# A change to a kernel

A Trainium2 kernel in raw Bass. Each change is traced through the code before it is run; then its result is given, and at the end why.

## The inputs

From the reference program:

~~~python
D_MODEL = 1024
BATCH = 1
SEQ = 512
DEPTH = 1
FOX_HEADS = 8
FOX_HEAD_DIM = 64
FOX_WIDTH = FOX_HEADS * FOX_HEAD_DIM
DIFF_HEADS = 4
DIFF_QK_DIM = 64
DIFF_V_DIM = 2 * DIFF_QK_DIM
DIFF_WIDTH = DIFF_HEADS * DIFF_V_DIM
BRANCH_WIDTH = 512
N_BRANCHES = 2
BLOCK_Q = 128
ROPE_THETA = 10000.0
NORM_EPS = 1e-6
SUBLN_EPS = 1e-5
SPLIT_SIZES = [
    FOX_WIDTH,
    FOX_WIDTH,
    FOX_WIDTH,
    FOX_HEADS,
    FOX_WIDTH,
    DIFF_HEADS * 2 * DIFF_QK_DIM,
    DIFF_HEADS * 2 * DIFF_QK_DIM,
    DIFF_WIDTH,
    DIFF_WIDTH,
    N_BRANCHES * D_MODEL,
]
N_IN = sum(SPLIT_SIZES)
SPLIT_POINTS = [int(v) for v in np.cumsum(SPLIT_SIZES)[:-1]]
MEM_LEN = 256
A_HEADS = 8
A_HEAD_DIM = 64
A_WIDTH = A_HEADS * A_HEAD_DIM
MOBA_BLOCK = 256
MOBA_TOPK = 3
Q_BLOCK = 128
G_HEADS = 4
G_WIDTH = D_MODEL - A_WIDTH
G_HEAD_V = G_WIDTH // G_HEADS
G_KEY_WIDTH = G_WIDTH // 2
G_HEAD_K = G_KEY_WIDTH // G_HEADS
G_GATE_RANK = 16
G_GATE_NORM = 16.0
G_CHUNK = 64
X_HEADS = 4
def setup_inputs(seed=0):
    out = dict(first_inputs(seed))
    for name, value in second_inputs(seed + 1).items():
        if name != "x":
            out[name + "_2"] = value
    return out
def setup_inputs(seed=0):
    import zlib
    import numpy as np
    out = dict(_drawn_inputs(seed))
    spreads = {}
    factors = {'b_gate_2': 3.925,
     'g_norm_2': 4.151,
     'norm_xattn_2': 8.0,
     'norm_mem_2': 8.0,
     'norm_mlp_2': 6.568}
    for name, (base, spread) in spreads.items():
        noise = np.random.default_rng([zlib.crc32(name.encode()), seed]).standard_normal(out[name].shape)
        drawn = base * np.exp(spread * noise) if base else spread * noise
        out[name] = __import__('jax').numpy.asarray(drawn.astype(out[name].dtype))
    for name, factor in factors.items():
        out[name] = (out[name] * factor).astype(out[name].dtype)
    return out
~~~

## The kernel

This version passes the check below. Parts that the changes do not touch are left out, as marked.

~~~python
from contextlib import ExitStack
import math
import numpy as np
import concourse.bass as bass
from concourse import mybir
F32 = mybir.dt.float32
F32R = mybir.dt.float32r
BF16 = mybir.dt.bfloat16
I32 = mybir.dt.int32
ALU = mybir.AluOpType
ACT = mybir.ActivationFunctionType
AX = mybir.AxisListType.X
P = 128
T = 512
NT = T // P
D = 1024
KT = D // P
MEM = 256
HD = 64
FF_CHUNKS = 4
# ... lines 21 to 28 left out
BIAS_COLS = 384
LEVELS = [64, 32, 16, 8, 4, 2, 1]
HALF = 1024
SLOTS = 4
# ... lines 33 to 35 left out
class Plan:
    def __init__(self):
        self.halves, self.groups = {}, {}
        self.half_name, self.half_last_step = [], []
        self.group_step, self.kind, self.act_n, self.dve_n = [], [], [], []
        self.steps = 0
    def half(self, name, n=1):
# ... lines 43 to 55 left out
    def t_halves(self, name, kind, n=1):
        for _ in range(n):
            self.group(name, kind)
            self.half(name)
    def m_quarters(self, name, kind, pairs=1, tiles=NT):
        for _ in range(pairs):
            for _ in range(3):
                self.steps += 1
                self.half(name)
            self.group(name, kind, tiles)
            self.half(name)
# ... lines 67 to 70 left out
    def attention(self, name, kind, tiles, per_head, filling):
        for m in range(tiles + 5):
            if fill_ends(filling, m) is not None:
                at = filling_at(filling, m)
                phase, groups = FILLING[filling][at.unit][0], FILLING[filling][at.unit][4]
# ... lines 76 to 82 left out
FILLING = {"fox": [("qa", 2, 0, 4, 2), ("ka", 2, 8, 4, 2), ("za", 0, 16, 5, 4)],
# ... lines 84 to 90 left out
        self.unit, self.group, self.part, self.place = unit, group, part, place
def filling_at(attention, m):
    place = 0
    for u, (_, _, first, span, groups) in enumerate(FILLING[attention]):
        if first <= m < first + groups * span:
            group, part = divmod(m - first, span)
# ... lines 97 to 111 left out
def make_plan():
# ... lines 113 to 123 left out
    for _ in range(4):
        p.t_halves("gates", "A", 4)
        for _ in range(2):
            p.group("gates", "D", 2)
            p.half("gates")
    p.m_quarters("out1", "AD", 2)
# ... lines 130 to 137 stand in the diff
        p.group("levels", "D", 4)
        if lev % 2 == 1:
            p.t_halves("rg", "A")
    p.group("gla_pv", "A", 4)
    p.group("gnorm", "A", 4)
# ... lines 143 to 156 left out
PLAN = make_plan()
S0 = {"fox": 0, "diff": 32, "moba": 64, "x": 96}
R0 = {"norm1": 0, "fox": 8, "diff": 40, "mix": 56, "moba": 64, "mem": 96, "nx": 100, "x": 108, "nmlp": 124}
# ... lines 160 to 162 left out
N0 = {"norm1": 0, "mix": 4, "mem": 8, "nx": 10, "nmlp": 14, "final": 18, "post": 22}
def shape_constants():
    half = HD // 2
# ... lines 166 to 173 left out
    one_hot = (np.arange(32)[:, None] == bucket[None, :]).astype(np.float32)
# ... lines 175 to 179 left out
    def __init__(self, half=0, step=0, act=0, dve=0):
        self.half, self.step, self.act, self.dve = half, step, act, dve
HERE = Offsets()
def gate_offsets(i):
    return Offsets(half=i * 12, step=i * 16, act=i * 8, dve=i * 8)
def mlp_offsets(i):
    return Offsets(half=i * 16, step=i * 22, act=i * 8, dve=i * 16)
def two_blocks_kernel(nc, a, out):
# ... lines 188 to 199 left out
    G, K_, ST, AN, DN = PLAN.groups, PLAN.kind, PLAN.group_step, PLAN.act_n, PLAN.dve_n
    U, LAST = PLAN.halves, PLAN.half_last_step
    with ExitStack() as ctx:
        def region(*sets):
# ... lines 204 to 211 left out
            ctx.enter_context(nc.sbuf_tensor(f"region_of_{sets[0][0][0]}", [P, (size + 31) // 32 * 8], F32))
            return made
        def sb(name, shape, dt):
            return ctx.enter_context(nc.sbuf_tensor(name, shape, dt))
        def sem(name):
            return ctx.enter_context(nc.semaphore(name))
        w_raw = [sb(f"w_raw{i}", [P, HALF], F32) for i in range(2)]
        w_hi = [sb(f"w_hi{i}", [P, HALF], F32R) for i in range(SLOTS)]
        w_lo = [sb(f"w_lo{i}", [P, HALF], F32R) for i in range(SLOTS)]
        B = {}
# ... lines 222 to 257 left out
        ident = sb("ident", [P, P], F32)
        flip = sb("flip", [P, P], F32R)
        ones = sb("ones", [P, P], F32)
        bias_c = sb("bias_c", [P, 256], F32R)
        ident_b = sb("ident_b", [P, P], BF16)
# ... lines 263 to 265 left out
        b_forget = sb("b_forget", [P, 1], F32)
        g_subln = sb("g_subln", [P, 1], F32)
        b_gate = sb("b_gate", [P, 2], F32)
        g_gain = sb("g_gain", [P, 1], F32)
        rp_table = sb("rp_table", [P, 8], F32)
# ... lines 271 to 282 left out
        lin = ctx.enter_context(nc.psum_tensor("lin", [P, 4, T], F32))
        sc = ctx.enter_context(nc.psum_tensor("sc", [P, 2, T], F32))
        tr = ctx.enter_context(nc.psum_tensor("tr", [P, 2, T], F32))
        w_loaded = [sem(f"w_loaded{i}") for i in range(2)]
# ... lines 287 to 293 stand in the diff
        consts_made = sem("consts_made")
        small_in = sem("small_in")
        x_in_s = [sem(f"x_in{t}") for t in range(NT)]
        sq_done = sem("sq_done")
        var_done = sem("var_done")
        rstd_done = sem("rstd_done")
# ... lines 300 to 302 left out
        tr_lo = sem("tr_lo")
# ... lines 304 to 313 left out
        small_in2 = sem("small_in2")
        gain_in = [sem(f"gain_in{i}") for i in range(6)]
# ... lines 316 to 343 left out
        gla_in = sem("gla_in")
# ... lines 345 to 354 left out
        u_lo_s = sem("u_lo_s")
        final_ready = sem("final_ready")
        out_done = sem("out_done")
        def as_f32(ap):
            return ap.bitcast(F32)
        def blocks(buf, slot, i):
            base = buf[:, slot, P * i:P * i + P]
            return bass.AP(base.tensor, base.offset, [list(base.ap[0]), [PT_STRIDE, i + 1], [1, P]])
        def diagonal(buf, slot):
            return buf[:, slot, :].rearrange("p (a b) -> p a b", b=P)[:, 0:13:4, :]
# ... lines 365 to 370 stand in the diff
            return w[r:r + 256, c:c + T].rearrange("(k p) n -> p k n", p=P)
        def source(name, n):
            if name in ("fa", "qa", "ka", "za", "qb", "kb", "zb"):
                return t_source(w_in, C1[name] + P * n)
            if name in ("glr", "qg", "kg", "rg", "qa2", "ka2"):
                return t_source(w_in_2, C2["glr" if name == "glr" else name[0:2]] + P * n)
            if name in ("kx", "xq"):
                return t_source(w_xkv if name == "kx" else w_xq, P * n)
            if name in ("out2g", "out2"):
                return m_source(w_out_2, (T if name == "out2g" else 0) + 256 * (n % 2), T * (n // 2))
            if name in ("xo_a", "xo_b"):
                return m_source(w_xo, (0 if name == "xo_a" else T) + 256 * (n % 2), T * (n // 2))
            w, c0 = {"va": (w_in, C1["va"]), "vb": (w_in, C1["vb"]), "out1": (w_out, 0), "vg": (w_in_2, C2["vg"]),
                     "va2": (w_in_2, C2["va"]), "vx": (w_xkv, D)}[name]
            return m_source(w, 256 * (n % 4), c0 + T * (n // 4))
# ... lines 386 to 395 stand in the diff
        assert gate_offsets(1).half % SLOTS == 0 and mlp_offsets(1).half % SLOTS == 0
        block = ctx.enter_context(nc.Block())
        @block.sync
        def _(sp):
            def load_half(u, src, off=None):
                if u >= 2:
                    split_done(sp, u - 2, off or HERE)
                if off is not None:
                    sp.sem_inc(w_slot_free, 1)
                k, n = src.shape[1], src.shape[2]
                dst = w_raw[u % 2][:, :].rearrange("p (k n) -> p k n", k=k)
# ... lines 407 to 413 stand in the diff
                for c in range(2):
                    for n, w, c0 in ((0, w_in, C1["gA"]), (1, w_in, C1["gB"]), (2, w_branch, 0)):
                        for h in range(2):
                            cols = bass.ds(i * 512 + (c0 + 256 * c + P * h), P)
                            load_half(U["gates"][6 * c + 2 * n + h], w[:, cols].rearrange("(k p) n -> p k n", p=P), off)
            for u in range(U["out1"][0], U["mlp"][0]):
                load_half(u, source(*PLAN.half_name[u]))
            with sp.Fori(0, FF_CHUNKS) as i:
# ... lines 422 to 425 left out
                for j in range(2):
                    for q in range(4):
                        rows = bass.ds(i * D + 256 * q, 256)
                        src = w_down[rows, T * j:T * j + T].rearrange("(k p) n -> p k n", p=P)
                        load_half(U["mlp"][8 + 4 * j + q], src, off)
            for t in range(NT):
                sp.wait_ge(final_ready, t + 1)
                sp.dma_start(x_out[:, t, :], B["x_res"][:, t, :]).then_inc(out_done, 16)
            sp.wait_ge(out_done, 16 * NT)
            sp.wait_ge(x1_parked, 16 * NT)
            sp.wait_ge(beta_out, 32)
        @block.gpsimd
        def _(pool):
            own = [0]
            def link(ins):
                own[0] += 1
                ins.then_inc(pool_self, 1)
                pool.wait_ge(pool_self, own[0])
            def root(n):
                pool.wait_ge(var_done, n + 1)
                pool.tensor_tensor(rstd[:, n:n + 1], var[:, n:n + 1], minus_half[:, :], ALU.pow)\
                    .then_inc(rstd_done, 1)
# ... lines 448 to 454 stand in the diff
            for buf, sign, base in ((ident[:, :], -1, 0), (flip[:, :], 1, 1 - P), (ident_b[:, :], -1, 0)):
                link(pool.affine_select(out=buf, in_=as_f32(buf) if buf.dtype == F32R else buf, compare_op=ALU.not_equal, fill=1.0,
                                        base=base, pattern=[[sign, P]], channel_multiplier=1))
            pool.affine_select(out=future_b[:, :], in_=future_b[:, :], compare_op=ALU.is_ge, fill=FAR, base=0,
# ... lines 459 to 474 stand in the diff
                    own, other = 64 * head, 64 - 64 * head
                    pool.tensor_copy(B["k_hh"][other:other + 64, 2 * c + head, :],
                                     B["k_hh"][own:own + 64, 2 * c + head, :]).then_inc(k_twice, 1)
# ... lines 478 to 491 left out
            for c in range(8):
# ... lines 493 to 496 left out
                pool.tensor_tensor(t_b, t_b, B["rope_s"][:, :], ALU.mult).then_inc(rot_mul, 1)
# ... lines 498 to 515 left out
            pool.wait_ge(lin_step, ST[G["out1"][7]])
# ... lines 517 to 519 left out
            pool.wait_ge(tr_done, R0["mix"] + 8)
# ... lines 521 to 523 left out
            pool.wait_ge(lin_step, ST[G["gla_pv"][3]])
# ... lines 525 to 539 left out
        def _(pe):
            def bank(g, cols=T):
                return lin[:, g % 4, 0:cols]
            def claim(g, off=HERE):
                k = g - 4
                if k < 0:
                    return
                if "D" in K_[k]:
                    pe.wait_ge(dve_evac, DN[k] + off.dve)
                else:
                    pe.wait_ge(act_evac, AN[k] + off.act)
            def three(o, lh, ll, rh, rl, start, stop):
                pe.matmul(o, lh, rh, start=start, stop=False)
                pe.matmul(o, lh, rl, start=False, stop=False)
                return pe.matmul(o, ll, rh, start=False, stop=stop)
            def slots(u, k):
                return (b[u % SLOTS][:, :].rearrange("p (k n) -> p k n", k=k) for b in (w_hi, w_lo))
            def t_product(name, n, k0, k1, rh, rl, off=HERE, cols=T):
                g, u = G[name][n], U[name][n]
                if k0 == 0:
                    claim(g, off)
                    split_done(pe, u, off)
                wh, wl = slots(u, KT)
                for k in range(k0, k1):
                    mm = three(bank(g, cols), wh[:, k, :], wl[:, k, :], rh[:, k, 0:cols], rl[:, k, 0:cols],
# ... lines 565 to 570 stand in the diff
                    pe.wait_ge(dve_evac, DN[G["subln"][3]] - 3 + first + off.dve)
                else:
                    claim(g, off)
                split_done(pe, u, off)
                wh, wl = slots(u, KT)
                for k in range(KT):
                    mm = three(bank(g), wh[:, k, :], wl[:, k, :], hh[:, k, :], hl[:, k, :], k == 0, k == KT - 1)
                mm.then_inc(lin_step, 1)
            def m_product(name, n, k0, k1, lh, ll, first_k=0, ready=lambda k: None):
# ... lines 580 to 582 left out
                for k in range(k0, k1):
                    if k % 2 == 0:
                        split_done(pe, u + k // 2)
                    wh, wl = slots(u + k // 2, 2)
                    ready(k)
                    f = first_k + k
                    mm = three(bank(g), lh[:, f, c], ll[:, f, c], wh[:, k % 2, :], wl[:, k % 2, :], k == 0, k == 3)
                if k1 == 4:
                    mm.then_inc(lin_step, 1)
            def t_groups(name, n0, n1, rh, rl, **kw):
                for n in range(n0, n1):
                    t_product(name, n, 0, KT, rh, rl, **kw)
            def branch_half(u, g, off):
                split_done(pe, u, off)
                wh, wl = slots(u, KT)
                for br in range(2):
                    claim(g + br, off)
                    pe.wait_ge(y_lo_s, 4 * br + 4)
                    for k in range(4 * br, 4 * br + 4):
                        mm = three(bank(g + br), wh[:, k, :], wl[:, k, :], B["y_hi"][:, k, :], B["y_lo"][:, k, :],
                                   k % 4 == 0, k % 4 == 3)
                    mm.then_inc(lin_step, 1)
            def m_quarters(name, u0, g0, lh, ll, off=HERE, tiles=NT, ready=lambda kh: None):
                u, g = U[name][u0], G[name][g0]
                for q in range(4):
                    if q % 2 == 0:
                        ready(q // 2)
                    split_done(pe, u + q, off)
                    wh, wl = slots(u + q, 2)
                    for t in range(tiles):
                        if q == 0:
                            claim(g + t, off)
                        for k in range(2):
                            c = slice(P * t, P * t + P)
                            f = 2 * q + k
                            mm = three(bank(g + t), lh[:, f, c], ll[:, f, c], wh[:, k, :], wl[:, k, :],
                                       f == 0, f == 7)
                        if q == 3 or t == tiles - 1:
                            mm.then_inc(lin_step, 1)
            def turn_tile(name, t, src):
                pe.wait_ge(h_ready, H0[name] + t + 1)
                for half in range(2):
                    r = R0[name] + 2 * t + half
                    if r >= 2:
                        pe.wait_ge(tr_lo, r - 1)
                    for b in range(4):
                        c = P * (4 * half + b)
                        mm = pe.transpose(tr[:, r % 2, P * b:P * b + P], src[:, c:c + P], ident[:, :])
                    mm.then_inc(tr_done, 1)
            def turn_probs(r, src, n):
                if r >= 2:
                    pe.wait_ge(tr_lo, r - 1)
                for j in range(n):
                    mm = pe.transpose(tr[:, r % 2, P * j:P * j + P], src(j), ident[:, :])
                mm.then_inc(tr_done, 1)
# ... lines 638 to 654 left out
            def stacked_values(g, g_v, r, h):
                claim(g)
                pe.wait_ge(dve_evac, DN[g_v])
                pe.wait_ge(tr_lo, r)
                for j in range(NT):
# ... lines 660 to 663 left out
                    mm = pe.matmul(o, v, B["pt_lo"][:, h % 2, c], start=False, stop=(j == NT - 1))
                mm.then_inc(lin_step, 1)
            def attention(name, tiles, scores, turn, values):
                for m in range(tiles + 5):
# ... lines 668 to 672 left out
                    if at is not None:
                        phase, n0, _, span, _ = FILLING[name][at.unit]
                        if phase == "out2g":
                            ready = (lambda k: pe.wait_ge(y_lo_s, 9 + k)) if at.place == 4 else (lambda k: None)
                            m_product(phase, n0 + at.group, 4 * at.part // span, 4 * (at.part + 1) // span,
                                      B["yg_hi"], B["yg_lo"], ready=ready)
                        elif phase == "xo_a":
                            if at.place == 4:
                                pe.wait_ge(dve_evac, DN[G["x_pv"][3]])
                            m_product(phase, n0 + at.group, 0, 4, hh, hl)
                        else:
                            t_product(phase, n0 + at.group, KT * at.part // span, KT * (at.part + 1) // span, hh, hl)
# ... lines 685 to 697 stand in the diff
            def fox_scores(m):
                h, i = m // 4, m % 4
                if i == 0:
                    heads_ready("qa", "ka", h, 0)
# ... lines 702 to 723 left out
            def diff_values(h):
                g = G["diff_pv"][h]
                claim(g)
                pe.wait_ge(tr_lo, R0["diff"] + 4 * h + 4)
                for j in range(NT):
                    c = slice(T * j, T * j + T - P * j)
                    v = B["v_hl"][:, j, :]
                    mm = three(lin[:, g % 4, P * j:T], v[:, P * h:P * h + P], v[:, T + P * h:T + P * h + P],
                               B["pt_hi"][:, h % 2, c], B["pt_lo"][:, h % 2, c], j == 0, j == NT - 1)
                mm.then_inc(lin_step, 1)
            attention("diff", 16, diff_scores, diff_turn, diff_values)
            for h in range(4):
# ... lines 736 to 738 left out
                pe.matmul(bank(g), ones[:, :], B["t_sq"][:, h % 2, :], start=True, stop=True).then_inc(lin_step, 1)
            with pe.Fori(0, 2) as it:
                off = gate_offsets(it)
                for c in range(2):
                    for n in range(4):
                        gate_group(U["gates"][6 * c + n], G["gates"][8 * c + n], n if c == 0 else None, off)
                    for n in range(2):
# ... lines 746 to 769 stand in the diff
                rows = slice(HD * (h % 2), HD * (h % 2) + HD)
                kd, kx, qe = B["g_kd"][rows, h // 2, :], B["g_kx"][rows, h // 2], B["g_qe"][rows, h // 2, :]
                own = [kd[:, P * j:P * j + P] for j in range(3)]
                for part, pairs in enumerate(([(own[0], 1), (kx[:, 0], 2), (kx[:, 1], 3)],
# ... lines 774 to 776 left out
                    for n, (key, i) in enumerate(pairs):
                        mm = pe.matmul(lin[:, g % 4, P * n:P * n + P], key, qe[:, P * i:P * i + P],
                                       start=True, stop=True)
                    mm.then_inc(lin_step, 1)
            for lev in range(len(LEVELS) + 1):
                for h in range(4):
# ... lines 783 to 790 left out
                    for t in range(NT):
                        c = slice(P * t, P * t + P)
                        mm = pe.matmul(lin[:, g % 4, c], key[:, c], query[:, c], start=True, stop=True)
                    mm.then_inc(lin_step, 1)
                if lev % 2 == 1:
                    t_product("rg", lev // 2, 0, KT, hh, hl)
            for h in range(4):
# ... lines 798 to 801 left out
                for j in range(NT):
                    mm = pe.matmul(lin[:, g % 4, P * j:T], B["g_v"][:, j, P * h:P * h + P],
                                   B["g_a"][:, h, T * j:T * j + T - P * j], start=(j == 0), stop=(j == NT - 1))
                mm.then_inc(lin_step, 1)
            for h in range(4):
# ... lines 807 to 809 left out
                pe.matmul(bank(g), ones[:, :], B["g_d"][:, 0, h % 2, :], start=True, stop=True).then_inc(lin_step, 1)
# ... lines 811 to 830 left out
            for n in range(8):
                m_product("out2", n, 0, 4, B["y_hi"], B["y_lo"],
                          ready=(lambda k: pe.wait_ge(y_lo_s, 13 + k)) if n == 0 else (lambda k: None))
# ... lines 834 to 836 left out
            pe.wait_ge(tr_lo, R0["mem"] + 4)
# ... lines 838 to 842 left out
            pe.wait_ge(tr_lo, R0["nx"] + 8)
            t_groups("xq", 0, 4, hh, hl)
            def x_scores(m):
# ... lines 846 to 850 left out
                for kk in range(2):
                    f = 2 * h + kk
                    c = slice(P * i, P * i + P)
                    mm = three(sc[:, s % 2, 0:MEM], B["xq_hi"][:, f, c], B["xq_lo"][:, f, c], B["xk_hi"][:, f, :],
                               B["xk_lo"][:, f, :], kk == 0, kk == 1)
                mm.then_inc(s_done, 1)
# ... lines 857 to 859 left out
            def x_values(h):
                pe.wait_ge(tr_lo, R0["x"] + 4 * h + 4)
                for dv in range(2):
                    g = G["x_pv"][2 * h + dv]
                    claim(g)
                    for j in range(2):
                        c = slice(256 * h + P * dv, 256 * h + P * dv + P)
                        k = slice(T * j, T * j + T)
                        mm = three(bank(g), B["xv_hi"][:, j, c], B["xv_lo"][:, j, c], B["xpt_hi"][:, h % 2, k],
                                   B["xpt_lo"][:, h % 2, k], j == 0, j == 1)
                    mm.then_inc(lin_step, 1)
            attention("x", 16, x_scores, x_turn, x_values)
# ... lines 872 to 886 stand in the diff
            def link(ins):
                own[0] += 1
                ins.then_inc(act_self, 1)
                act.wait_ge(act_self, own[0])
            def step(g, off=HERE):
                act.wait_ge(lin_step, ST[g] + off.step)
# ... lines 893 to 896 left out
            def split_hi(u, off=None):
                raw_ready(act, u, off)
                slot_free(act, u, off)
                act.activation(w_hi[u % SLOTS][:, :], w_raw[u % 2][:, :], ACT.Copy).then_inc(w_hi_s, 1)
            def next_hi(name, n, off=None):
                split_hi(U[name][n] + SLOTS, off)
            def load(dst, src, s):
                act.dma_start(dst, src).then_inc(s, 16)
# ... lines 905 to 912 stand in the diff
                act.activation(junk, x, ACT.Square, accum_out=sumsq[:, n, half:half + 1]).then_inc(sq_done, 1)
            def turned_hi(r, out):
                act.wait_ge(tr_done, r + 1)
                act.activation(out, tr[:, r % 2, :].rearrange("p (b c) -> p b c", b=4), ACT.Copy).then_inc(tr_hi, 1)
            def turned_tile_hi(name, t, buf):
# ... lines 918 to 959 left out
            def lower_half(g, tmp):
                act.activation(tmp, lin[64:128, g % 4, :], ACT.Copy).then_inc(act_evac, 1)
            def soft_log(x, t1, t2, done):
                link(act.activation(t1, x, ACT.Abs))
                link(act.activation(t2, t1, ACT.Exp, scale=-1.0))
                act.activation(t1, t2, ACT.Ln, bias=ones[0:t1.shape[0], 0:1]).then_inc(done, 1)
            def copy_lin(g, out, scale=1.0):
                step(g)
                act.activation(out, bank(g), ACT.Copy, scale=scale).then_inc(act_evac, 1)
            def head_roots(g0, y, sq, root, eps, free):
# ... lines 970 to 973 left out
                for h in range(4):
                    step(g0 + h)
                    if h >= 2:
# ... lines 977 to 1000 stand in the diff
            soft_log(B["y_0"][0:8, 0, :], B["y_0"][0:8, 1, :], B["y_0"][0:8, 2, :], fa_ln)
            next_hi("fa", 0)
            def queries_hi(name, c):
# ... lines 1004 to 1025 left out
            def causal_exps(name, r0):
                def f(m):
                    i, n = m % 4, P * (m % 4 + 1)
                    if m >= 4:
                        act.wait_ge(tr_done, R0[name] + m - 3)
# ... lines 1031 to 1102 left out
            def split_y(n, k):
                if n < 8:
                    act.wait_ge((ya_gated, yb_gated)[k // 4], k % 4 + 1)
                src = B["y_0"][:, k, :] if k < 4 else B["y_1"][:, k - 4, :]
# ... lines 1107 to 1141 left out
            def out_tile(j, t):
# ... lines 1143 to 1145 left out
                act.activation(B["junk_y"][:, :], bank(g), ACT.Square,
                               accum_out=sumsq[:, N0["post"] + t, j:j + 1]).then_inc(act_evac, 1)
# ... lines 1148 to 1153 left out
            for n in range(NT + 4):
# ... lines 1155 to 1162 left out
                if 0 <= n - 2 < NT:
# ... lines 1164 to 1166 left out
                    act.dma_start(x1_dram[:, t, :], B["x_m"][:, t, :]).then_inc(x1_parked, 16)
                if 0 <= n - 4 < NT:
                    turned_tile_hi("mix", n - 4, B["h_hi"])
            act.wait_ge(beta_ready, 1)
            act.dma_start(bias_dram[0:8, :], as_f32(B["beta_hi"][0:8, :])).then_inc(beta_out, 16)
            act.dma_start(bias_dram[8:16, :], as_f32(B["beta_lo"][0:8, :])).then_inc(beta_out, 16)
            act.wait_ge(beta_out, 32)
            with nc.allow_non_contiguous_dma(reason="overlapping rows: entry (p, c) is distance entry 1 + p + c"):
                first = 0
                for place in bias_places:
                    n = place.shape[1] // 256
                    src = bass.AP(bias_dram.tensor, first * BIAS_COLS + 1, [[1, P], [BIAS_COLS, n], [1, 256]])
                    act.dma_start(as_f32(place).rearrange("p (h c) -> p h c", h=n), src).then_inc(bias_in, 16)
                    first += n
            step(G["glr"][0])
            act.activation(B["g_lr"][0:16, :], lin[0:16, G["glr"][0] % 4, :], ACT.Copy).then_inc(act_evac, 1)
            next_hi("glr", 0)
# ... lines 1184 to 1194 stand in the diff
                act.activation(d, d, ACT.Exp).then_inc(ge_done, 1)
            for n in range(2):
                act.wait_ge(gd_done, n + 1)
                act.activation(B["g_d"][:, n], B["g_d"][:, n], ACT.Exp).then_inc(ge_done, 1)
# ... lines 1199 to 1209 left out
            for h in range(4):
                g = G["cross"][2 * h]
                step(g)
                act.activation(B["g_a"][:, h, P:4 * P], lin[:, g % 4, 0:3 * P], ACT.Copy).then_inc(act_evac, 1)
# ... lines 1214 to 1341 left out
                    turned_tile_hi("nmlp", n - 2, B["h_hi"])
            def mlp_chunk(it, ahead):
                off = mlp_offsets(it)
                for c in range(8):
                    g = G["mlp"][c]
                    act.wait_ge(lin_step, ST[g] + off.step)
                    act.wait_ge(dve_evac, (DN[g - 2] if c >= 2 else DN[G["mlp"][0] - 1]) + off.dve)
                    act.activation(B["relu"][:, c % 2, :], bank(g), ACT.Relu).then_inc(act_evac, 1)
                    act.wait_ge(dve_evac, DN[g] + off.dve)
                    act.activation(B["u_hi"][:, c, :], B["u_f"][:, c % 2, :], ACT.Copy).then_inc(u_hi_s, 1)
# ... lines 1352 to 1361 left out
        def _(dve):
            own = [0]
            def link(ins):
                own[0] += 1
                ins.then_inc(dve_self, 1)
                dve.wait_ge(dve_self, own[0])
# ... lines 1368 to 1374 stand in the diff
            def bank(g, cols=T):
                return lin[:, g % 4, 0:cols]
            def after_scalar(g, off=HERE):
                dve.wait_ge(act_evac, AN[g] + off.act)
            def variance(n, halves=1, done=var_done):
                src = sumsq[:, n, 0:1]
                if halves == 2:
                    link(dve.tensor_tensor(src, src, sumsq[:, n, 1:2], ALU.add))
                dve.tensor_scalar(var[:, n:n + 1], src, 1.0 / D, EPS, ALU.mult, ALU.add).then_inc(done, 1)
            def normed(name, t, out, x, gain):
                if t >= 2:
                    dve.wait_ge(tr_done, R0[name] + 2 * (t - 1))
                dve.wait_ge(rstd_done, N0[name] + t + 1)
                n = N0[name] + t
                dve.scalar_tensor_tensor(out, x, rstd[:, n:n + 1], gain, ALU.mult, ALU.mult).then_inc(h_ready, 1)
            def turned_tile_lo(name, t, hi, lo):
                for half in range(2):
# ... lines 1392 to 1394 left out
                    dve.tensor_tensor(lo[:, k, c], tr[:, r % 2, :].rearrange("p (b c) -> p b c", b=4),
                                      as_f32(hi[:, k, c]), ALU.subtract).then_inc(tr_lo, 1)
# ... lines 1397 to 1415 left out
            def row_max(s, n):
                dve.wait_ge(s_done, s + 1)
                dve.reduce_max(neg_max[:, s:s + 1], sc[:, s % 2, 0:n], AX, negate=True).then_inc(s_max, 1)
# ... lines 1419 to 1453 left out
            def soft_sum(x, t1, done, ready):
                dve.wait_ge(done, ready)
                link(dve.scalar_tensor_tensor(x, x, 0.0, t1, ALU.min, ALU.subtract))
            def v_heads(name):
# ... lines 1458 to 1460 left out
                for t in range(NT):
                    after_scalar(g0 + t)
                    v = B["v_hl"][:, t, :].rearrange("p (h s d) -> p h s d", h=8, s=2)
                    dve.tensor_tensor(v[:, :, 1, :], bank(g0 + t).rearrange("p (h d) -> p h d", h=8),
                                      as_f32(v[:, :, 0, :]), ALU.subtract).then_inc(dve_evac, 1)
                next_lo(name, 3)
            def head_norms(g0, y, root):
                for h in range(4):
                    after_scalar(g0 + h)
                    link(dve.reciprocal(root[:, h % 2, :], root[:, h % 2, :]))
                    dve.tensor_tensor(y[:, h, :], y[:, h, :], root[:, h % 2, :], ALU.mult).then_inc(y_norm, 1)
            def split_y(n, k):
                src = B["y_0"][:, k, :] if k < 4 else B["y_1"][:, k - 4, :]
                dve.wait_ge(y_hi_s, n + 1)
                if 8 <= n < 12:
                    lo_part(B["yg_lo"][:, k - 4, :], src, B["yg_hi"][:, k - 4, :]).then_inc(y_lo_s, 1)
# ... lines 1477 to 1493 stand in the diff
            link(dve.tensor_scalar(g_subln[:, :], g_subln[:, :], 1.0 - LAM_INIT, None, ALU.mult))
            dve.wait_ge(small_in2, 16 * 4)
            pairs = B["lam_v"][:, :, :].rearrange("p (a b) d -> p a b d", b=2)
            link(dve.tensor_tensor(pairs[:, :, 0, :], pairs[:, :, 0, :], pairs[:, :, 1, :], ALU.mult))
# ... lines 1498 to 1505 left out
            dve.wait_ge(h_ready, H0["norm1"] + 4)
            dve.memset(f_one, 1.0)
            dve.tensor_scalar(fx, lin[0:8, g % 4, :], b_forget[0:8, :], None, ALU.add).then_inc(dve_evac, 1)
# ... lines 1509 to 1534 left out
            for c in range(4):
                y = B["y_0"][:, c, :]
                dve.tensor_tensor(y, y, B["y_1"][:, c, :], ALU.mult).then_inc(ya_gated, 1)
# ... lines 1538 to 1601 left out
            with dve.Fori(0, 2) as it:
                off = gate_offsets(it)
                for c in range(2):
                    for n in range(4):
                        next_lo("gates", 6 * c + n, off)
                    for n in range(2):
# ... lines 1608 to 1618 left out
                        dve.tensor_tensor(B["m_lo"][:, tile, :], B["t_c"][:, n:n + 1, :],
                                          as_f32(B["m_hi"][:, tile, :]), ALU.subtract).then_inc(mg_lo, 1)
# ... lines 1621 to 1623 left out
            dve.wait_ge(gain_in[1], 16)
            dve.wait_ge(gain_in[2], 16)
            dve.wait_ge(x_again, 16 * NT)
            def gained(j, t):
                g, c = G["out1"][4 * j + t], slice(T * j, T * j + T)
                after_scalar(g)
                dve.tensor_tensor(B["y_m"][:, t, c], bank(g), B["gain"][:, 0, c], ALU.mult).then_inc(dve_evac, 1)
# ... lines 1631 to 1636 left out
            for n in range(NT + 4):
# ... lines 1638 to 1650 left out
                if 0 <= n - 2 < NT:
                    dve.wait_ge(sq_done, Q0["mix"] + n - 1)
# ... lines 1653 to 1657 left out
                    turned_tile_lo("mix", n - 4, B["h_hi"], B["h_lo"])
# ... lines 1659 to 1661 left out
            dve.tensor_scalar(B["beta"][0:8, :], lin[0:8, g % 4, 0:BIAS_COLS], B["g_x"][0:8, 0, 0:1], None,
                              ALU.subtract).then_inc(dve_evac, 1)
            dve.wait_ge(dve_evac, DN[g])
            link(dve.memset(B["beta"][0:8, 257:BIAS_COLS], FAR))
            link(dve.tensor_copy(B["beta_hi"][0:8, :], B["beta"][0:8, :]))
            lo_part(B["beta_lo"][0:8, :], B["beta"][0:8, :], B["beta_hi"][0:8, :]).then_inc(beta_ready, 1)
# ... lines 1668 to 1673 stand in the diff
                dve.tensor_scalar(B["g_x"][:, dt, :], bank(g), b_gate[:, dt:dt + 1], None, ALU.add)\
                    .then_inc(dve_evac, 1)
            soft_sum(B["g_x"][:, :, :], B["g_d"][:, 0], gla_ln, 1)
            link(dve.tensor_scalar(B["g_x"][:, :, :], B["g_x"][:, :, :], 1.0 / 16.0, None, ALU.mult))
# ... lines 1678 to 1684 left out
            def level_distance(lev):
# ... lines 1686 to 1692 left out
                dve.tensor_tensor(d_second, second, middle, ALU.subtract).then_inc(gd_done, 1)
            def level_operands(lev):
# ... lines 1695 to 1700 left out
                dve.tensor_tensor(z_first, e_first, halves(B["g_k"][:, :, :], s)[0], ALU.mult)
                dve.tensor_tensor(z_second, e_second, halves(B["g_q"][:, :, :], s)[1], ALU.mult).then_inc(gz_done, 1)
# ... lines 1703 to 1713 left out
            for dt in range(2):
                ins = dve.tensor_tensor(B["g_d"][:, 0, dt, :].rearrange("p (n c) -> p n c", c=P),
                                        last[:, dt].to_broadcast([P, NT, P]), b4[:, dt], ALU.subtract)
# ... lines 1717 to 1724 stand in the diff
            for dt in range(2):
                kd, kx = B["g_kd"][:, dt, :], B["g_kx"][:, dt]
                link(dve.tensor_scalar(kx[:, 0, :], kd[:, 0:P], g_tail[:, dt, 1:2], None, ALU.mult))
                dve.tensor_scalar(kx[:, 1, :], kx[:, 0, :], g_tail[:, dt, 2:3], None, ALU.mult)
                ins = dve.tensor_scalar(kx[:, 2, :], kd[:, P:2 * P], g_tail[:, dt, 2:3], None, ALU.mult)
# ... lines 1730 to 1732 left out
            dve.wait_ge(gla_in, 48)
# ... lines 1734 to 1896 left out
                    turned_tile_lo("nmlp", n - 2, B["h_hi"], B["h_lo"])
# ... lines 1898 to 1933 left out
def kernel(**inputs):
# ... lines 1935 to 1942 left out
    tensors["bias_dram"] = nc.dram_tensor("bias_dram", (16, BIAS_COLS), F32, kind="Internal").ap()
# ... lines 1944 to 1947 left out
~~~

## The check

Each version is built for the chip and then run in the instruction-level simulator with its race detector on. The run must end, and the outputs must be finite and agree with the reference within bounds. A version can fail by a data race, a semaphore race, a deadlock, NaN or inf, wrong values, a read of memory that it has not written, or a refusal by the build. The simulator fills memory that was never written with NaN and refuses most reads of bytes that still belong to an earlier tile.

## Change 1, to the kernel above

~~~diff
--- before.py
+++ after.py
@@ -130,8 +130,9 @@
     p.group("bias", "D")
     p.t_halves("glr", "A")
     p.t_halves("qg", "A", 2)
+    p.t_halves("kg", "A")
     p.group("gup", "D", 2)
-    p.t_halves("kg", "A", 2)
+    p.t_halves("kg", "A")
     p.m_quarters("vg", "A")
     p.group("cross", "A", 8)
     for lev in range(len(LEVELS) + 1):
@@ -287,7 +288,8 @@
         w_slot_free = sem("w_slot_free")
         w_hi_s = sem("w_hi_s")
         w_lo_s = sem("w_lo_s")
-        w_first_s = sem("w_first_s")
+        ones_made = sem("ones_made")
+        gain_spread = sem("gain_spread")
         lin_step = sem("lin_step")
         act_evac = sem("act_evac")
         dve_evac = sem("dve_evac")
@@ -365,6 +367,8 @@
         bias_places = [B["bias_a"][:, :], B["bias_b"][:, :], c_row[:, :], bias_c[:, :]]
         bias_16 = [place[:, 256 * n:256 * n + 256] for place in bias_places for n in range(place.shape[1] // 256)]
         fox_tmp = B["px"][:, P_COLS:P_COLS + 2 * T].rearrange("p (s t) -> p s t", s=2)
+        def column(name):
+            return a[name].rearrange("l d -> d l")
         def t_source(w, c0):
             return w[:, c0:c0 + P].rearrange("(k p) n -> p k n", p=P)
         def m_source(w, r, c):
@@ -386,10 +390,7 @@
         def raw_ready(engine, u, off=None):
             engine.wait_ge(w_loaded[u % 2], 16 * (u // 2 + 1) + (off or HERE).half * 8)
         def split_done(engine, u, off=HERE):
-            if u == 0:
-                engine.wait_ge(w_first_s, 1)
-            else:
-                engine.wait_ge(w_lo_s, u + off.half)
+            engine.wait_ge(w_lo_s, u + 1 + off.half)
         def slot_free(engine, u, off=None):
             if u >= SLOTS:
                 engine.wait_ge(lin_step, LAST[u - SLOTS] + (off or HERE).step)
@@ -407,7 +408,17 @@
                 sp.dma_start(dst, src).then_inc(w_loaded[u % 2], 16)
             for t in range(NT):
                 sp.dma_start(B["x_m"][:, t, :], x_in[:, t, :]).then_inc(x_in_s[t], 16)
-            for u in range(U["gates"][0]):
+            for u in range(2):
+                load_half(u, source(*PLAN.half_name[u]))
+            for n, name in enumerate(("lambda_q1", "lambda_k1", "lambda_q2", "lambda_k2")):
+                sp.dma_start(B["lam_v"][:, n, :], a[name][0:1, :].partition_broadcast(P)).then_inc(small_in2, 16)
+            with nc.allow_non_contiguous_dma(reason="one column of a few hundred bytes each"):
+                sp.dma_start(b_forget[0:8, :], column("b_forget")).then_inc(small_in, 16)
+                sp.dma_start(g_subln[:, :], column("g_subln")).then_inc(small_in, 16)
+                sp.dma_start(b_gate[:, :], a["b_gate_2"].rearrange("l (t p) -> p (l t)", p=P)).then_inc(small_in, 16)
+                sp.dma_start(g_gain[:, :], column("g_norm_2")).then_inc(small_in, 16)
+            sp.dma_start(rp_table[0:32, :], a["rp_table_2"]).then_inc(small_in, 16)
+            for u in range(2, U["gates"][0]):
                 load_half(u, source(*PLAN.half_name[u]))
             with sp.Fori(0, 2) as i:
                 off = gate_offsets(i)
@@ -448,7 +459,9 @@
             def normalise(v, s, p):
                 pool.wait_ge(s_rec, v + 1)
                 pool.tensor_scalar(p, p, rden[:, s:s + 1], 1.0, ALU.mult, ALU.mult).then_inc(s_norm, 1)
-            for buf, value in ((ident[:, :], 0.0), (as_f32(flip[:, :]), 0.0), (ones[:, :], 1.0), (ident_b[:, :], 0.0),
+            pool.memset(ones[:, :], 1.0).then_inc(ones_made, 1)
+            pool.wait_ge(ones_made, 1)
+            for buf, value in ((ident[:, :], 0.0), (as_f32(flip[:, :]), 0.0), (ident_b[:, :], 0.0),
                                (future_b[:, :], 0.0), (as_f32(c_row[:, :]), 0.0), (minus_half[:, :], -0.5),
                                (eps_n[:, 0:1], SUBLN_EPS), (eps_n[:, 1:2], EPS)):
                 link(pool.memset(buf, value))
@@ -459,16 +472,12 @@
                                pattern=[[-1, P]], channel_multiplier=1).then_inc(consts_made, 1)
             for t in range(NT):
                 root(N0["norm1"] + t)
-            raw_ready(pool, 0)
-            link(pool.tensor_scalar(w_hi[0][:, :], w_raw[0][:, :], 1.0, 1.0, ALU.mult, ALU.mult))
-            pool.tensor_tensor(w_lo[0][:, :], w_raw[0][:, :], as_f32(w_hi[0][:, :]), ALU.subtract)\
-                .then_inc(w_first_s, 1)
             def empty_rows(n):
                 for head in range(2):
                     rows = slice(64 - 64 * head, 128 - 64 * head)
                     pool.memset(as_f32(B["k_l"][rows, head:8:2, :]), 0.0).then_inc(k_empty, 1)
                     pool.wait_ge(k_empty, 2 * n + head + 1)
-            pool.wait_ge(w_first_s, 1)
+            pool.wait_ge(rstd_done, N0["norm1"] + 4)
             empty_rows(0)
             def keys_twice(n, c):
                 for head in range(2):
@@ -565,6 +574,30 @@
                                k == 0, k == KT - 1)
                 if k1 == KT:
                     mm.then_inc(lin_step, 1)
+            def t_part(name, n, part, rh, rl, off=HERE):
+                g, u = G[name][n], U[name][n]
+                if part == 0:
+                    claim(g, off)
+                    split_done(pe, u, off)
+                wh, wl = slots(u, KT)
+                c = slice(256 * part, 256 * part + 256)
+                for k in range(KT):
+                    mm = three(lin[:, g % 4, c], wh[:, k, :], wl[:, k, :], rh[:, k, c], rl[:, k, c], k == 0, k == KT - 1)
+                if part == 1:
+                    mm.then_inc(lin_step, 1)
+            def turn_and_start(norm, src, groups, turns, between=lambda: None):
+                for t in range(2):
+                    turn_tile(norm, t, src(t))
+                pe.wait_ge(tr_lo, R0[norm] + 4)
+                for i, (name, n) in enumerate(groups):
+                    t_part(name, n, 0, B["h_hi"], B["h_lo"])
+                    for t in range(2, 4):
+                        if turns[t - 2] == i:
+                            turn_tile(norm, t, src(t))
+                between()
+                pe.wait_ge(tr_lo, R0[norm] + 8)
+                for name, n in groups:
+                    t_part(name, n, 1, B["h_hi"], B["h_lo"])
             def gate_group(u, g, first, off):
                 if first is not None:
                     pe.wait_ge(act_evac, AN[g - 4] + off.act)
@@ -685,13 +718,14 @@
                     if values_head(m) is not None:
                         values(values_head(m))
             pe.wait_ge(consts_made, 1)
-            for t in range(NT):
-                turn_tile("norm1", t, B["h_m"][:, t % 2, :])
-            pe.wait_ge(tr_lo, R0["norm1"] + 8)
+            pe.wait_ge(gain_in[0], 16)
+            for j in range(2):
+                mm = pe.matmul(sc[:, j, :], ones[0:1, :], B["gain"][0:1, 0, T * j:T * j + T], start=True, stop=True)
+            mm.then_inc(gain_spread, 1)
+            turn_and_start("norm1", lambda t: B["h_m"][:, t % 2, :], [("fa", 0), ("qa", 0)], (0, 1))
             hh, hl = B["h_hi"], B["h_lo"]
-            t_groups("fa", 0, 1, hh, hl)
-            for name in ("qa", "ka"):
-                t_groups(name, 0, 2, hh, hl)
+            t_groups("qa", 1, 2, hh, hl)
+            t_groups("ka", 0, 2, hh, hl)
             m_quarters("va", 0, 0, hh, hl)
             pe.wait_ge(c_ready, 1)
             pe.wait_ge(k_empty, 2)
@@ -746,24 +780,22 @@
                         branch_half(U["gates"][6 * c + 4 + n], G["gates"][8 * c + 4 + 2 * n], off)
             for j in range(2):
                 m_quarters("out1", 4 * j, 4 * j, B["m_hi"], B["m_lo"], ready=lambda kh: pe.wait_ge(mg_lo, 4 * kh + 4))
-            for t in range(NT):
-                turn_tile("mix", t, B["h_m"][:, t % 2, :])
-            g = G["bias"][0]
-            claim(g)
-            pe.wait_ge(gla_in, 48)
-            pe.wait_ge(small_in, 16 * 5)
-            pe.matmul(lin[0:8, g % 4, 0:BIAS_COLS], rp_table[0:32, :], B["one_hot"][0:32, :], start=True, stop=True)\
-                .then_inc(lin_step, 1)
-            pe.wait_ge(tr_lo, R0["mix"] + 8)
-            t_groups("glr", 0, 1, hh, hl)
-            t_groups("qg", 0, 2, hh, hl)
+            def bias_row():
+                g = G["bias"][0]
+                claim(g)
+                pe.wait_ge(gla_in, 48)
+                pe.wait_ge(small_in, 16 * 5)
+                pe.matmul(lin[0:8, g % 4, 0:BIAS_COLS], rp_table[0:32, :], B["one_hot"][0:32, :], start=True, stop=True)\
+                    .then_inc(lin_step, 1)
+            turn_and_start("mix", lambda t: B["h_m"][:, t % 2, :], [("glr", 0), ("qg", 0), ("qg", 1), ("kg", 0)], (1, 3),
+                           bias_row)
             pe.wait_ge(act_evac, AN[G["glr"][0]])
             for dt in range(2):
                 g = G["gup"][dt]
                 claim(g)
                 pe.matmul(bank(g), B["g_up"][0:16, P * dt:P * dt + P], B["g_lr"][0:16, :], start=True, stop=True)\
                     .then_inc(lin_step, 1)
-            t_groups("kg", 0, 2, hh, hl)
+            t_groups("kg", 1, 2, hh, hl)
             m_quarters("vg", 0, 0, hh, hl)
             pe.wait_ge(gz_done, 1)
             for h in range(4):
@@ -872,15 +904,17 @@
             pe.wait_ge(dve_evac, DN[G["x_pv"][7]])
             for n in range(8):
                 m_product("xo_b", n, 0, 4, hh, hl, first_k=4)
-            for t in range(NT):
-                turn_tile("nmlp", t, B["h_m2"][:, t % 2, :])
-            pe.wait_ge(tr_lo, R0["nmlp"] + 8)
-            with pe.Fori(0, FF_CHUNKS) as it:
+            def mlp_down(it, off):
+                for j in range(2):
+                    m_quarters("mlp", 8 + 4 * j, 8 + 4 * j, B["u_hi"], B["u_lo"], off,
+                               ready=lambda kh: pe.wait_ge(u_lo_s, it * 8 + (4 * kh + 4)))
+            turn_and_start("nmlp", lambda t: B["h_m2"][:, t % 2, :], [("mlp", n) for n in range(4)], (0, 1))
+            t_groups("mlp", 4, 8, hh, hl)
+            mlp_down(0, HERE)
+            with pe.Fori(1, FF_CHUNKS) as it:
                 off = mlp_offsets(it)
                 t_groups("mlp", 0, 8, hh, hl, off=off)
-                for j in range(2):
-                    m_quarters("mlp", 8 + 4 * j, 8 + 4 * j, B["u_hi"], B["u_lo"], off,
-                           ready=lambda kh: pe.wait_ge(u_lo_s, it * 8 + (4 * kh + 4)))
+                mlp_down(it, off)
         @block.scalar
         def _(act):
             own = [0]
@@ -905,8 +939,6 @@
             def row(name):
                 return a[name][0:1, :].partition_broadcast(P) if len(a[name].shape) == 2 else \
                     a[name].rearrange("(o d) -> o d", o=1).partition_broadcast(P)
-            def column(name):
-                return a[name].rearrange("l d -> d l")
             def square_sum(q, n, x, junk, half=0):
                 if q > 0:
                     act.wait_ge(sq_done, q)
@@ -977,24 +1009,19 @@
                         act.wait_ge(y_norm, free + h - 1)
                     act.activation(root[:, h % 2, :], bank(g0 + h), ACT.Sqrt, scale=1.0 / P, bias=eps)\
                         .then_inc(act_evac, 1)
-            load(B["gain"][:, 0, :], row("g_pre"), gain_in[0])
-            for n, name in enumerate(("lambda_q1", "lambda_k1", "lambda_q2", "lambda_k2")):
-                load(B["lam_v"][:, n, :], row(name), small_in2)
-            with nc.allow_non_contiguous_dma(reason="one column of a few hundred bytes each"):
-                load(b_forget[0:8, :], column("b_forget"), small_in)
-                load(g_subln[:, :], column("g_subln"), small_in)
-                load(b_gate[:, :], a["b_gate_2"].rearrange("l (t p) -> p (l t)", p=P), small_in)
-                load(g_gain[:, :], column("g_norm_2"), small_in)
-            load(rp_table[0:32, :], a["rp_table_2"], small_in)
-            act.wait_ge(consts_made, 1)
+            load(B["gain"][0:1, 0, :], a["g_pre"][0:1, :] if len(a["g_pre"].shape) == 2 else
+                 a["g_pre"].rearrange("(o d) -> o d", o=1), gain_in[0])
+            act.wait_ge(ones_made, 1)
             link(act.activation(lam_e[:, 0:1], ones[:, 0:1], ACT.Square))
             for t in range(NT):
                 act.wait_ge(x_in_s[t], 16)
                 square_sum(Q0["norm1"] + t, N0["norm1"] + t, B["x_m"][:, t, :], B["junk"][:, :])
             for t in range(NT):
                 turned_tile_hi("norm1", t, B["h_hi"])
-                if t >= 1:
-                    split_hi(t)
+                if t % 2 == 0:
+                    split_hi(t // 2)
+            for u in range(2, 4):
+                split_hi(u)
             act.wait_ge(lam_ready, 1)
             act.activation(lam_e[:, :], lam_d[:, :], ACT.Exp).then_inc(lam_exp, 1)
             act.wait_ge(dve_evac, DN[G["fa"][0]])
@@ -1184,11 +1211,12 @@
             for c in range(2):
                 copy_lin(G["qg"][c], B["g_q"][:, c, :], HD ** -0.5)
                 next_hi("qg", c)
+            copy_lin(G["kg"][0], B["g_k"][:, 0, :])
+            next_hi("kg", 0)
             act.wait_ge(dve_evac, DN[G["gup"][1]])
             soft_log(B["g_x"][:, :, :], B["g_d"][:, 0], B["g_d"][:, 1], gla_ln)
-            for c in range(2):
-                copy_lin(G["kg"][c], B["g_k"][:, c, :])
-                next_hi("kg", c)
+            copy_lin(G["kg"][1], B["g_k"][:, 1, :])
+            next_hi("kg", 1)
             def level_exp(lev):
                 act.wait_ge(gd_done, lev + 3)
                 d = B["g_d"][:, lev % 2]
@@ -1368,7 +1396,7 @@
             def step(g, off=HERE):
                 dve.wait_ge(lin_step, ST[g] + off.step)
             def split_lo(u, off=None):
-                dve.wait_ge(w_hi_s, u + (off or HERE).half)
+                dve.wait_ge(w_hi_s, u + 1 + (off or HERE).half)
                 lo_part(w_lo[u % SLOTS][:, :], w_raw[u % 2][:, :], w_hi[u % SLOTS][:, :]).then_inc(w_lo_s, 1)
             def next_lo(name, n, off=None):
                 split_lo(U[name][n] + SLOTS, off)
@@ -1477,17 +1505,20 @@
                 else:
                     lo_part(B["y_lo"][:, k, :], src, B["y_hi"][:, k, :]).then_inc(y_lo_s, 1)
             dve.wait_ge(consts_made, 1)
-            dve.wait_ge(gain_in[0], 16)
             for n in range(NT + 2):
                 if n < NT:
                     dve.wait_ge(sq_done, Q0["norm1"] + n + 1)
                     variance(N0["norm1"] + n)
                 if 0 <= n - 1 < NT:
                     t = n - 1
-                    normed("norm1", t, B["h_m"][:, t % 2, :], B["x_m"][:, t, :], B["gain"][:, 0, :])
+                    if t == 0:
+                        dve.wait_ge(gain_spread, 1)
+                    normed("norm1", t, B["h_m"][:, t % 2, :], B["x_m"][:, t, :], sc[:, :, :].rearrange("p a b -> p (a b)"))
                 if 0 <= n - 2 < NT:
                     turned_tile_lo("norm1", n - 2, B["h_hi"], B["h_lo"])
-            for u in range(1, 4):
+                    if n % 2 == 0:
+                        split_lo((n - 2) // 2)
+            for u in range(2, 4):
                 split_lo(u)
             dve.tensor_tensor(pick[:, :], ident[:, 0:8], ident[:, 32:40], ALU.add)
             dve.wait_ge(small_in, 16 * 5)
@@ -1668,6 +1699,7 @@
             next_lo("glr", 0)
             for c in range(2):
                 next_lo("qg", c)
+            next_lo("kg", 0)
             for dt in range(2):
                 g = G["gup"][dt]
                 step(g)
@@ -1717,8 +1749,7 @@
             ins.then_inc(gd_done, 1)
             dve.tensor_copy(B["g_d"][:, 1], B["g_b"][:, :, :]).then_inc(gd_done, 1)
             dve.wait_ge(act_evac, AN[G["kg"][1]])
-            for c in range(2):
-                next_lo("kg", c)
+            next_lo("kg", 1)
             dve.wait_ge(ge_done, 3)
             dve.tensor_tensor(B["g_qe"][:, :, :], B["g_d"][:, 1], B["g_q"][:, :, :], ALU.mult)
             link(dve.tensor_tensor(B["g_kd"][:, :, :], B["g_d"][:, 0], B["g_k"][:, :, :], ALU.mult))
~~~

### Trace

1. Hunks, in order.
- Plan: first `kg` group and half move ahead of the two `gup` groups.
- Semaphores: `w_first_s` goes; `ones_made` and `gain_spread` appear. `split_done` becomes `w_lo_s >= u + 1`, and `split_lo` waits `w_hi_s >= u + 1`.
- `column` moves up. SP takes over the small loads (`small_in`, `small_in2`) between halves 1 and 2.
- Pool: `ones` is set first under `ones_made`; Pool's split of half 0 goes; `empty_rows(0)` follows a `rstd_done` wait.
- PE: new `t_part` and `turn_and_start`, used for norm1, mix and nmlp; two matmuls spread the gain into `sc`; `bias_row` becomes a callback; `kg` 0 is pulled forward; the mlp loop is peeled once.
- ACT: `gain` loads one row; splits are reordered; `copy_lin` of `kg` 0 comes before the `gup` wait.
- DVE: the norm1 gain is read from `sc`; splits and `next_lo("kg", ...)` are reordered.

2. Weight counting. Pool used to split half 0 outside `w_hi_s` and `w_lo_s`, so half u had number u. Now ACT splits halves 0, 1, 2, 3 in order and DVE does the same, so half u is number u + 1 on both semaphores. `w_lo_s >= u + 1` and `w_hi_s >= u + 1` agree with that. The only printed waits on `w_first_s` were in `split_done` and before `empty_rows(0)`, and both are replaced.

3. Gain row. ACT writes `B["gain"][0:1, 0, :]`, and PE waits `gain_in[0]` at 16. Operands are `ones[0:1, :]` as [1, 128] and a [1, 512] slice, both F32 at partition 0; each output is one bank of `sc`. Does PE see `ones` written? `pe.wait_ge(consts_made, 1)` comes first, and on Pool that increment follows the wait on `ones_made`. DVE waits `gain_spread` at 1, attached to the second matmul; MATMULs complete in program order per the Trainium skill's TensorE page, so both banks are filled. The `scalar_tensor_tensor` then has one PSUM tensor input, which the PSUM page allows. The `sc` reads finish before `h_ready` reaches its fourth norm1 count, and PE passes that in `turn_tile` for tile 3, ahead of any fox score.

4. norm1 order. PE turns tiles 0 and 1, then waits `tr_lo >= 4`. DVE at n = 2 runs `normed` 1, `turned_tile_lo` 0 and `split_lo(0)`; at n = 3 it runs `normed` 2, which needs `tr_done` 2, then `turned_tile_lo` 1. PE does `fa` part 0, which needs `w_lo_s` 1, then turns tile 2 because `turns[0] == 0`. Does `qa` part 0 wait on something behind it? It needs `w_lo_s >= 2`, that is `split_lo(1)` at n = 4, after `normed` 3 (`tr_done` 4, met) and `turned_tile_lo` 2 (tile 2 is already issued). ACT does `split_hi(1)` after tile 2's hi parts. No cycle here; tile 3 follows `qa` part 0, then `tr_lo >= 8`.

5. Two parts in one bank. Part 0 covers columns 0:256 for all k, part 1 covers 256:512. The `start` of part 1 clears the whole bank's written bits, but part 0 has finished accumulating and its data stay. The bits for 256:512 are then clear or freshly set by part 1's own first matmul. Parts of different groups lie in different banks while the four are consecutive. The values hold.

6. `turn_and_start("mix", ...)` with groups glr 0, qg 0, qg 1, kg 0. The plan now reads `p.group("bias", "D")`, `p.t_halves("glr", "A")`, `p.t_halves("qg", "A", 2)`, `p.t_halves("kg", "A")`. `t_halves` calls `self.group(name, kind)` once per half. With bias at index b: glr is b + 1, qg 0 is b + 2, qg 1 is b + 3 and kg 0 is b + 4. Since `bank` uses `g % 4`, kg 0 has bias's bank.

7. What does the claim for kg 0 wait for? `t_part` with part 0 calls `claim(g, off)`; there `k = g - 4` is b. `K_[b]` is "D", so PE executes `pe.wait_ge(dve_evac, DN[b])`: DVE must already have evacuated the bias group.

8. Where is the bias matmul issued? In `bias_row`, passed as `between`. Running `turn_and_start`:
- turn tiles 0 and 1, wait `tr_lo >= R0["mix"] + 4`.
- i = 0: glr part 0, claiming out1's group b - 3; no turn, because turns are (1, 3).
- i = 1: qg 0 part 0 claims b - 2; then tile 2 is turned.
- i = 2: qg 1 part 0 claims b - 1.
- i = 3: kg 0 part 0 claims b. Tile 3 would be turned only after it.
- `between()` follows the loop.

PE therefore waits for bias's evacuation before it has issued the bias product.

9. Can something else lift `dve_evac` to `DN[b]`? The printed bias evacuation is `dve.tensor_scalar(B["beta"][0:8, :], lin[0:8, g % 4, 0:BIAS_COLS], ...).then_inc(dve_evac, 1)`, followed at once by `dve.wait_ge(dve_evac, DN[g])`, so `DN[b]` counts that very increment. The D groups before it are out1's and already counted; the next D group is `gup`, later on both PE and DVE.

Could DVE run the bias evacuation without the product? Lines 1659 to 1661, just before it, are left out, so the `step` there is not seen. DVE must also get past its mix loop first: `turned_tile_lo("mix", n - 4, ...)` at the last trip needs tile 3's transposes, and PE issues tile 3 only after kg 0 part 0. So DVE stops in that loop, before the evacuation, whatever the unseen wait says. That makes a second edge of the same cycle: PE at kg 0's claim waits on DVE; DVE waits on tile 3, queued behind that claim on PE.

10. Does an earlier claim hide it? Claims of b - 3 to b - 1 are out1 groups with kind "AD", evacuated before the mix norm reaches `h_ready`, so PE does reach kg 0. Its weights are no matter; `claim` comes ahead of `split_done`.

11. The remaining places.
- nmlp uses four mlp groups in four banks, and claims fall on xo_b groups issued before; there is no `between`.
- The peel of the mlp loop keeps `it * 8` and `mlp_offsets(it)` from 1 onward.
- The `kg` 0 copy on ACT before the `gup` wait matches the new group order, and `next_lo("kg", 0)` on DVE comes before the `gup` steps.
- SP's small loads keep five increments of 16 on `small_in` and four on `small_in2`, matching `16 * 5` and `16 * 4`.

None of these comes before the mix stage in a way that fails.

12. Weighing. The one fault found is the cycle at kg 0: PE waits `dve_evac >= DN[bias]`, while the bias product and mix tile 3 both stand behind that wait on the same in-order engine. It holds on every schedule. The norm1 stage before it is ordered by `gain_spread`, `tr_lo` and `w_lo_s`. The forecast is that the run will stop for ever in the mix stage, with no wrong value or race met first.

Verdict before the run: it deadlocks (chance of passing: 3 in 100).

### Result

The version deadlocked.

~~~text
DeadlockException: Deadlock detected!
simulate(): machine quiescent with 25 timeline(s) still parked — deadlock:
  core 0 I-275: parked on SemWait { wait: SyncWait { sync_type: semaphore, id: 104, ant_name: Some("w_lo_s"), wait_mode: sem_ge_imm, wait_value: Some(70), wait_reg: None }, receive_overhead_ns: 0 }
  core 0 I-3304: parked on SemWait { wait: SyncWait { sync_type: semaphore, id: 109, ant_name: Some("dve_evac"), wait_mode: sem_ge_imm, wait_value: Some(58), wait_reg: None }, receive_overhead_ns: 12 }
  core 0 I-790: parked on SemWait { wait: SyncWait { sync_type: semaphore, id: 120, ant_name: Some("tr_done"), wait_mode: sem_ge_imm, wait_value: Some(64), wait_reg: None }, receive_overhead_ns: 35 }
  core 0 I-7931: parked on SemWait { wait: SyncWait { sync_type: semaphore, id: 120, ant_name: Some("tr_done"), wait_mode: sem_ge_imm, wait_value: Some(63), wait_reg: None }, receive_overhead_ns: 8 }
[cut]
~~~

## Trying a fix

Steps 6 to 9 found this cycle. I-3304's `dve_evac` 58 is likely kg 0's claim on bias. `tr_done` 63 and 64 are R0["mix"] + 7 and + 8, tile 3's two halves. The SP's `w_lo_s` 70 is downstream; the message is cut after four lines.

~~~diff
--- before.py
+++ after.py
@@ -788,6 +788,7 @@
                 pe.matmul(lin[0:8, g % 4, 0:BIAS_COLS], rp_table[0:32, :], B["one_hot"][0:32, :], start=True, stop=True)\
                     .then_inc(lin_step, 1)
-            turn_and_start("mix", lambda t: B["h_m"][:, t % 2, :], [("glr", 0), ("qg", 0), ("qg", 1), ("kg", 0)], (1, 3),
+            turn_and_start("mix", lambda t: B["h_m"][:, t % 2, :], [("glr", 0), ("qg", 0), ("qg", 1)], (1, 2),
                            bias_row)
+            t_groups("kg", 0, 1, hh, hl)
             pe.wait_ge(act_evac, AN[G["glr"][0]])
             for dt in range(2):
~~~

Tile 3 and the bias product now precede kg 0's claim, so DVE can leave the mix loop and evacuate bias. The three early groups use the other three banks. `lin_step` still counts bias, glr, qg 0, qg 1, kg 0, gup, as the plan does. No memory or semaphore is added. The remaining risk is a fault in later stages, such as the nmlp start or a left-out wait, that the deadlock hid. Chance of passing: 82 in 100.

The patched version passed the check.

The pass confirms that the wait cycle was the fault, and the stages after mix, with the nmlp start, now run through; nothing was run on a chip. The patch cures it by moving kg 0 behind tile 3 and `bias_row`. It gives up only kg 0's early first part: glr and both qg groups keep theirs, and kg 0 stays ahead of `gup`. Reading I-3304 as kg 0's claim stays likely.

## Why change 1 failed

The code gives the rule: an engine runs in order, so a wait holds everything queued behind it, and `claim` must not wait on an evacuation that needs such later work.

Before the change all four mix tiles and the bias product were issued ahead of glr. The group with bias's bank was then `gup` 0, whose claim came after both.

A chip would hang too, since these are the kernel's own semaphore waits (not run).

The trace in hindsight. Steps 7 to 9 decided it, and they hold. Step 5 leaves out that `bias_row` is issued between the two parts: had PE got that far, the bias product would have overwritten columns 0:256 of kg 0's part 0 on partitions 0 to 7, in the bank that step 6 says they share. So its "The values hold" is false for kg 0 in the mix call. In the patched version kg 0 starts after bias is evacuated, so this is gone too.

Recounted: kg 0 is b + 4 in the plan; norm1's `normed` 2 and 3 need `tr_done` 2 and 4; `split_lo(1)` falls at n = 4.

Step 10's order of the out1 evacuations, and step 11's nmlp claims, rest on left-out lines. The failing run settles that PE passed the first parts of glr and qg 0, since tile 2 was turned, and that norm1 did not stall. It did not reach the later stages, but the patched version keeps the nmlp code and the new weight counts, and passed.

To carry over. When products are moved ahead on an in-order engine with rotating banks, find the group each claim waits on, four back here, and check that its product, and everything else that its evacuating engine first needs from this engine, are issued before that claim.
